# A change to a kernel

A Trainium2 kernel in Tile. Each change is traced through the code before it is run; then its result is given, and at the end why.

## The inputs

From the reference program:

~~~python
D_MODEL = 1024
BATCH = 1
SEQ = 256
DEPTH = 2
N_EVEN = (DEPTH + 1) // 2
N_ODD = DEPTH // 2
EPS = 1e-6
CONF_WIDTH = D_MODEL // 2
CONF_KERNEL = 31
LRU_WIDTH = D_MODEL // 2
LRU_HEADS = 8
LRU_HEAD_DIM = LRU_WIDTH // LRU_HEADS
LRU_CONV = 4
LRU_C = 8.0
AB_IN = 2 * CONF_WIDTH + 2 * LRU_WIDTH
AB_OUT = CONF_WIDTH + LRU_WIDTH
ML_HEADS = 8
ML_V_DIM = D_MODEL
ML_HEAD_V = ML_V_DIM // ML_HEADS
ML_HEAD_QK = ML_HEAD_V // 2
ML_QK_DIM = ML_HEADS * ML_HEAD_QK
ML_CHUNK = 64
ML_IN = 2 * ML_QK_DIM + 2 * ML_V_DIM + 2 * ML_HEADS
D_FF = int(math.ceil(8 * D_MODEL / 3 / 256)) * 256
GRID_W = 64
CTX_LEN = 256
N_Q_HEADS = 8
N_KV_HEADS = 2
GQA_GROUP = N_Q_HEADS // N_KV_HEADS
HEAD_DIM = 64
WINDOW = 128
ATT_BLOCK = 128
ROPE_BASE = 10000.0
Q_DIM = N_Q_HEADS * HEAD_DIM
KV_DIM = N_KV_HEADS * HEAD_DIM
SG_GROUPS = 8
SG_HEAD = 64
SG_WIDTH = SG_GROUPS * SG_HEAD
SG_CHUNK = 128
EVEN_IN = Q_DIM + 2 * KV_DIM + 2 * SG_WIDTH
EVEN_MIX = Q_DIM + SG_WIDTH
CONV_WIDTH = D_MODEL
def setup_inputs(seed=0):
    out = dict(first_inputs(seed))
    for name, value in second_inputs(seed + 1).items():
        if name != "x":
            out[name + "_2"] = value
    return out
def setup_inputs(seed=0):
    import zlib
    import numpy as np
    out = dict(_drawn_inputs(seed))
    spreads = {}
    factors = {'lru_b_a': 8.0,
     'lru_b_x': 8.0,
     'ctx_2': 6.314,
     'c_ctx_2': 2.826,
     'b_ada_2': 2.928,
     'g_norm2_2': 3.016,
     'attn_sink_2': 8.0,
     'g_sgu_2': 6.092,
     'b_spatial_2': 6.629,
     'b_router_group_2': 8.0,
     'b_router_expert_2': 8.0}
    for name, (base, spread) in spreads.items():
        noise = np.random.default_rng([zlib.crc32(name.encode()), seed]).standard_normal(out[name].shape)
        drawn = base * np.exp(spread * noise) if base else spread * noise
        out[name] = __import__('jax').numpy.asarray(drawn.astype(out[name].dtype))
    for name, factor in factors.items():
        out[name] = (out[name] * factor).astype(out[name].dtype)
    return out
~~~

## The kernel

This version passes the check below. Parts that the changes do not touch are left out, as marked.

~~~python
from contextlib import ExitStack, contextmanager
import numpy as np
import concourse.bass as bass
import concourse.tile as tile
from concourse import mybir
from concourse._compat import with_exitstack
from concourse.bass import ds
F32 = mybir.dt.float32
F32R = mybir.dt.float32r
U32 = mybir.dt.uint32
AF = mybir.ActivationFunctionType
ALU = mybir.AluOpType
AX = mybir.AxisListType
PSUM = bass.MemoryType.PSUM
S = 256
D = 1024
# ... lines 17 to 19 left out
SLOT = 64
# ... lines 21 to 24 left out
LAST = 4
# ... lines 26 to 32 left out
NSPL = 4
KMID = 25
KEND = 28
ADAN = 10
ADA1 = 20
ADA3 = 44
PROV = 5
NPD = 7
# ... lines 41 to 48 stand in the diff
    a = w.reshape(8, 128, f // 128, 128).transpose(2, 1, 0, 3)
    return [a[i].reshape(128, 1024) for i in range(f // 128)]
def krows(w):
    return [w[i * 128:(i + 1) * 128] for i in range(w.shape[0] // 128)]
def halves(w):
    r = []
    for h in range(2):
        for i in range(0, w.shape[0], 256):
            a = w[i:i + 256, 512 * h:512 * h + 512]
            r.append(a.reshape(2, 128, 512).transpose(1, 0, 2).reshape(128, 1024))
    return r
PCOLS = {}
# ... lines 61 to 71 left out
for _name, _w in [
    ("ident", 128), ("tri", 128), ("iota", 65),
    ("mlmask", 256), ("ma", 128), ("mb", 128), ("rc", 256), ("rs", 256), ("perm", 128),
# ... lines 75 to 77 left out
NCST = _n
BROW = {"post_mix0": 0, "post_ffn0": 1, "post_mix1": 2, "post_ffn1": 3, "ml_vb": 4, "ml_ob": 5,
        "head_g": 6, "g_final": 7, "g_sgu": 8, "c": 9, "cctx": 10, "rb": 11}
def consts():
    f = np.float32
    c = np.zeros((128, NCST), f)
# ... lines 84 to 99 left out
    put("rs", np.tile(np.sin(ang.astype(np.float64)), (2, 1)))
# ... lines 101 to 109 left out
def host_layout(inp):
# ... lines 111 to 125 left out
    for b, taps in TAPS:
        d = np.zeros((128, 8, 128), f)
        for j, k in enumerate(taps):
            d[i, j, i] = g["conf_conv_w"][0, k, 128 * b:128 * b + 128]
        st.append(d.reshape(128, 1024))
        if b == 3 and taps[0] == 0:
            st.append(np.concatenate([bd(g["lru_w_a"]), bd(g["lru_w_x"])], axis=1))
# ... lines 133 to 152 left out
    st.append(np.zeros((128, 1024), f))
# ... lines 154 to 220 left out
class K:
    def __init__(self, ctx, tc, A, out):
        self.ctx, self.tc, self.A, self.out = ctx, tc, A, out
        nc = self.nc = tc.nc
        self.const = ctx.enter_context(tc.tile_pool(name="const", bufs=1))
        self.sm = ctx.enter_context(tc.tile_pool(name="sm", bufs=4))
# ... lines 227 to 233 left out
        self.n_cst = CST["mlmask"][0]
# ... lines 235 to 241 left out
        self.slots, self.held, self.sps = [], [], []
# ... lines 243 to 251 left out
    def banks(self, **n):
        with ExitStack() as es:
            for name, k in n.items():
                setattr(self, name, es.enter_context(self.tc.tile_pool(name=name, bufs=k, space=PSUM)))
            yield
# ... lines 257 to 262 left out
    def ring(self, es, n, side=None):
        self.n_pool += 1
        pool = es.enter_context(self.tc.tile_pool(name=f"ring{self.n_pool}", bufs=n, **({"side": side} if side else {})))
        self.slots = [pool] * n + self.slots
        es.callback(lambda: setattr(self, "slots", [p for p in self.slots if p is not pool]))
    def hold(self, es, n):
        old, self.slots = self.slots, []
        if n:
            self.ring(es, n, "right")
        self.held, self.slots = self.held + self.slots, old
    def slot(self, slots=None):
        slots = self.slots if slots is None else slots
        pool = slots.pop(0)
        slots.append(pool)
        return pool.tile([128, WT], F32, name="w")
    def cs(self, name):
        o, w = CST[name]
        if o >= self.n_cst:
            o -= self.n_cst
            return self.cst2[:, o:o + w]
# ... lines 283 to 286 left out
    def brow(self, name, n=D):
        t = self.brp.tile([128, D], F32, name="brow")
        i = BROW[name]
        self.nc.scalar.dma_start(t[:, :n], self.A["brow"][i:i + 1, :n].to_broadcast([128, n]))
# ... lines 291 to 293 left out
    def raw_w(self):
        i = self.n_w
        self.n_w += 1
        if i % 2 == 0:
            self.cur_w = self.slot()
            self.last_w = self.nc.sync.dma_start(self.cur_w, self.A["wst"][i // 2])
        return self.cur_w[:, (i % 2) * 1024:(i % 2) * 1024 + 1024]
    def split(self, w):
        n = w.shape[-1]
        sp = self.sps.pop(0)
        self.sps.append(sp)
# ... lines 305 to 308 left out
        with ExitStack() as es:
            if 0 <= self.fine < FINE - EARLY:
                for i in self.gates:
                    es.enter_context(self.tc.issue_after(i.ins))
            self.split_parts(hi, lo, w, n, step)
        return hi, lo
    def split_parts(self, hi, lo, w, n, step):
        for i in range(0, n, step):
            c = slice(i, i + step)
            self.nc.scalar.activation(hi[:, c], w[:, c], AF.Copy)
            self.nc.vector.tensor_sub(lo[:, c], w[:, c], hi[:, c].bitcast(F32))
    def split_to(self, hi, lo, v, eng=None):
        if eng == "v":
            self.nc.vector.tensor_copy(hi, v)
        else:
            self.nc.scalar.activation(hi, v, AF.Copy)
        return self.nc.vector.tensor_sub(lo, v, hi.bitcast(F32))
    def mm(self, *a, **k):
        self.nc.tensor.matmul(*a, **k)
    def bank(self):
        return self.ps.tile([128, 512], F32, name="ps")
    def ws(self, xT, w=None, bank=None):
# ... lines 331 to 333 left out
        o = (bank or self.bank)()[:, :S]
        xh, xl = xT
        for k in range(8):
            self.mm(o, hi[:, k], xh[:, k], start=(k == 0), stop=False)
            self.mm(o, hi[:, k], xl[:, k], start=False, stop=False)
            self.mm(o, lo[:, k], xh[:, k], start=False, stop=(k == 7))
        return o
    def acc4(self):
        return [[self.pa.tile([128, 512], F32, name="pa") for _ in range(2)] for _ in range(2)]
# ... lines 343 to 347 left out
    def ts(self, acc, y, first, last):
        ps = self.passes(y)
        for t in range(2):
            self.ts_t(acc, ps, t, first, last)
    def ts_t(self, acc, ps, t, first, last):
        c = slice(t * 128, t * 128 + 128)
        for i, (lhs, rhs) in enumerate(ps):
            for h in range(2):
                self.mm(acc[t][h], lhs[:, c], rhs[:, h * 512:h * 512 + 512], start=first and i == 0,
                        stop=last and i == len(ps) - 1)
    def acc2(self):
        return [self.pa.tile([128, 512], F32, name="pa") for _ in range(2)]
    def half(self, xT, acc=None):
        acc = acc or self.acc2()
# ... lines 362 to 366 left out
    def half_t(self, acc, xT, w, kp, t):
        c = slice(t * 128, t * 128 + 128)
        for i in range(2):
            k = 2 * kp + i
            rh, rl = (v[:, 512 * i:512 * i + 512] for v in w)
            self.mm(acc, xT[0][:, k, c], rh, start=(k == 0), stop=False)
            self.mm(acc, xT[0][:, k, c], rl, start=False, stop=False)
            self.mm(acc, xT[1][:, k, c], rh, start=False, stop=(k == 7))
    def norm_half(self, acc, *args, **kw):
        ws = []
        def between(*xT):
            for kp in range(4):
                ws.append(self.next_w())
# ... lines 380 to 384 left out
    def ts_last(self, acc, ys, finish, first=False):
        ps = [self.passes(y) for y in ys]
        n = len(ys) - 1
        for t in range(2):
            for i, p in enumerate(ps):
                self.ts_t(acc, p, t, first and i == 0, i == n)
            finish(t)
    def rstd(self, ss, n, w=1):
        nc = self.nc
        ms = self.sm.tile([128, 16], F32, name="ms")
        nc.vector.tensor_scalar(ms[:, :w], ss, 1.0 / n, EPS, op0=ALU.mult, op1=ALU.add)
        rs = self.sm.tile([128, 16], F32, name="rs")
        nc.gpsimd.tensor_tensor(rs[:, :w], ms[:, :w], self.mhalf[:, :w], op=ALU.pow)
        return rs[:, :w]
    def sumsq(self, v):
        j = self.wk.tile([128, 512], mybir.dt.bfloat16, name="junk", bufs=2)
# ... lines 401 to 413 stand in the diff
        nc = self.nc
        ms = self.sm.tile([128, 1], F32, name="ms2")
        nc.vector.tensor_scalar(ms, ss[:, 0:1], ss[:, 1:2], EPS, op0=ALU.add, op1=ALU.add)
        rs = self.sm.tile([128, 1], F32, name="rs2")
        self.last_pow = nc.gpsimd.tensor_tensor(rs, ms, self.mhalf[:, 0:1], op=ALU.pow)
        return rs
    def xhalf(self, x, t):
        return [x[:, t, 0:512], x[:, t, 512:1024]]
    def xn(self):
        return self.xnp.tile([128, 2, D], F32, name="xn")
    def hi_lo(self, pool):
        return [pool.tile([128, 8, S], F32R, name=n) for n in ("xTh", "xTl")]
    def norm_T(self, x, xn, gcol, shcol=None, xT=None, banks=None, rs=None, between=None):
# ... lines 427 to 429 left out
        banks = banks or [self.pa.tile([128, 512], F32, name="pa") for _ in range(4)]
        def evict(k, c):
            o = 256 * (k % 2)
            p = banks[k // 2][:, o + c.start:o + c.stop]
            if shcol is None:
                i = nc.scalar.activation(hi[:, k, c], p, AF.Copy, scale=gcol(k))
                j = nc.vector.scalar_tensor_tensor(lo[:, k, c], p, gcol(k), hi[:, k, c].bitcast(F32),
                                                   op0=ALU.mult, op1=ALU.subtract)
            else:
                v = self.wk.tile([128, S], F32, name="hm")[:, c]
# ... lines 440 to 442 left out
        for t in range(2):
            c = slice(128 * t, 128 * t + 128)
            r = rs[t] if rs else self.rstd2(self.meansq(self.xhalf(x, t)))
            with ExitStack() as es:
                if between and t == 0:
                    es.enter_context(self.ahead())
                nc.vector.tensor_scalar(xn[:, t], x[:, t], r, None, op0=ALU.mult)
                for k in range(8):
                    o = 256 * (k % 2) + 128 * t
                    nc.tensor.transpose(banks[k // 2][:, o:o + 128], xn[:, t, k * 128:k * 128 + 128], self.ident)
# ... lines 453 to 469 left out
    def post(self, acc, g):
        nc = self.nc
        self.xrs, self.early = [None, None], None
        def finish(t):
            ss = self.meansq(acc[t])
            tmp = self.wk.tile([128, 2, 512], F32, name="ptmp", bufs=self.n_tmp)
            for h in range(2):
                nc.vector.tensor_mul(tmp[:, h], acc[t][h], g[:, 512 * h:512 * h + 512])
            rs = self.rstd2(ss)
            self.add_x(t, tmp, rs)
        return finish
    def add_x(self, t, tmp, rs=None):
        nc = self.nc
        ss = self.sm.tile([128, 2], F32, name="xss")
        for h in range(2):
            x = self.x[:, t, 512 * h:512 * h + 512]
            if rs is None:
# ... lines 487 to 493 stand in the diff
        if name in self.taps:
            self.nc.sync.dma_start(self.taps[name], ap)
def phase_ab(self):
    nc, tc = self.nc, self.tc
    with ExitStack() as es:
        es.enter_context(self.banks(ps=4, pa=4))
        p = es.enter_context(tc.tile_pool(name="ab", bufs=1))
        w2 = es.enter_context(tc.tile_pool(name="ab2", bufs=2))
# ... lines 502 to 504 left out
        o, _ = PCOLS["lam"]
# ... lines 506 to 515 left out
        xT = self.norm_T(self.x, self.xn(), lambda k: self.pcol("g_mix", k))
# ... lines 517 to 527 left out
        for c in range(4):
            pr = self.ws(xT)
            nc.scalar.activation(rec[:, c, 4:], pr, AF.Identity, bias=self.pcol("ab_b", 12 + c))
# ... lines 531 to 534 left out
        pz = [self.bank() if n < 31 else None for n in n_dve]
        def conv_pe(taps):
            for c, ks in taps:
                d = self.raw_w().rearrange("p (k c) -> p k c", k=8)
                for j, k in enumerate(ks):
                    self.mm(pz[c][:, :S], d[:, j], y[:, c, 2 + k:2 + k + S], start=(k == n_dve[c]), stop=(k == 30))
# ... lines 541 to 545 left out
        for c in range(4):
# ... lines 547 to 551 left out
            for j, dst, b in ((0, r, "lru_ba"), (1, ii, "lru_bx")):
                ps = self.ps.tile([128, 512], F32, name="ps")
                self.mm(ps[:, :S], lrug[:, j, c], xr[:, c], start=True, stop=True)
# ... lines 555 to 575 left out
        for k in range(1, 31):
            for c in dv:
                if k < n_dve[c]:
                    with ExitStack() as order:
                        if k >= KMID:
                            order.enter_context(tc.issue_after(mid.ins))
                        if k >= KEND:
                            order.enter_context(tc.issue_after(end.ins))
# ... lines 584 to 591 left out
        ps = self.ps.tile([128, 512], F32, name="ps")
        for c in range(4):
            self.mm(ps[:, :S], ob, z[:, c], start=(c == 0), stop=(c == 3))
# ... lines 595 to 598 left out
        pv = self.bank()
        for t in range(2):
            for c in range(4):
                self.mm(pv[:, t:t + 1], sq[:, c, 128 * t:128 * t + 128], ones, start=(c == 0), stop=(c == 3))
# ... lines 603 to 606 left out
        ps = self.bank()
        for t in range(2):
            self.mm(ps[:, 128 * t:128 * t + 128], sd[:, t:t + 1].to_broadcast([128, 128]), self.ident,
                    start=True, stop=True)
        for c in range(4):
            nc.vector.tensor_mul(z[:, c], z[:, c], ps[:, :S])
            nc.scalar.activation(z[:, c], z[:, c], AF.Silu, scale=self.pcol("cln_g", c), bias=self.pcol("cln_b", c))
        self.cond()
        acc = self.acc4()
        yh, yl = xT
        ys = [(h[:, c],) for c in range(4)] + [(z[:, c],) for c in range(4 - NSPL)]
# ... lines 618 to 638 left out
def phase_ffn(self, l, tiles):
    nc, tc = self.nc, self.tc
    with ExitStack() as es:
        es.enter_context(self.banks(pa=4, ps=4))
        p = es.enter_context(tc.tile_pool(name="ffn", bufs=1))
        adap = es.enter_context(tc.tile_pool(name="adap", bufs=1))
        w2 = es.enter_context(tc.tile_pool(name="ffn2", bufs=3))
        gpost = self.brow(f"post_ffn{l}")
        xT = self.norm_T(self.x, self.xn(), lambda k: self.pcol("g_ffn", 8 * l + k), rs=self.xrs)
        acc = self.acc4()
# ... lines 649 to 667 left out
        for c in range(0, NC, 2):
            ys = gate_up(c)
# ... lines 670 to 677 left out
        ys = (before[1] + prev[1])[4 - LAST:]
# ... lines 679 to 684 left out
def phase_ml(self):
    nc, tc = self.nc, self.tc
    with ExitStack() as es:
        first = es.enter_context(ExitStack())
        first.enter_context(self.banks(ps=4, pn=2, pa=2))
        w2 = es.enter_context(tc.tile_pool(name="ml2", bufs=2))
# ... lines 691 to 693 left out
        acc = [self.bank() for _ in range(2)]
# ... lines 695 to 709 left out
        o_, _ = PCOLS["ml_gb"]
# ... lines 711 to 719 left out
        o2, _ = PCOLS["ml_qkb"]
# ... lines 721 to 744 left out
        ps = self.ps.tile([128, 512], F32, name="ps")
# ... lines 746 to 752 left out
        ss = p.tile([128, 2, 8], F32, name="hss")
        f = p.tile([128, 2, 8], F32, name="f")
        mask = self.cs("mlmask")
        def norms(c):
# ... lines 757 to 763 left out
            rs = self.rstd(sm[:, 2].rearrange("p t h -> p (t h)"), 128, 8).rearrange("p (t h) -> p t h", t=2)
# ... lines 765 to 800 left out
        es.enter_context(self.banks(ps=4, pa=4))
        yh, yl = xT
        acc = self.acc4()
# ... lines 804 to 820 left out
        ps = self.ps.tile([128, 512], F32, name="ps")
# ... lines 822 to 832 left out
def ada(self, p, tiles, n=3):
    nc = self.nc
    o = PCOLS["bada"][0]
    with self.background():
        cb = self.cb
        for i in tiles:
# ... lines 839 to 841 left out
            ctx = l == 0 and i < 16
# ... lines 843 to 855 left out
def gain(self, gname, l, sc):
    o, _ = PCOLS[gname]
# ... lines 858 to 862 left out
        ps = self.ps.tile([128, 512], F32, name="ps")
# ... lines 864 to 868 left out
def kv(self, xT, off, rope, w2, parts="kv"):
    nc, kc, vc = self.nc, self.kc, self.vc
    if "k" in parts:
        ps = self.ws(xT)
# ... lines 873 to 880 left out
    if "v" in parts:
        ps = self.ws(xT)
        t = w2.tile([128, S], F32, name="vt")
        nc.scalar.activation(t, ps, AF.Copy)
        pt = self.bank()
# ... lines 886 to 888 left out
def ctx_setup(self, pool):
    nc = self.nc
    self.kvp = pool
    self.cst2 = pool.tile([128, NCST - self.n_cst], F32, name="cst2")
    nc.sync.dma_start(self.cst2, self.A["cst"][:, self.n_cst:])
    self.cb = pool.tile([128, 2, D], F32, name="cb")
    self.kc = pool.tile([128, 2, 2 * S], F32, name="kc")
# ... lines 896 to 903 left out
def ctx_norm(self, cp, cx):
# ... lines 905 to 907 left out
    o, _ = PCOLS["g_n1"]
    nc.vector.scalar_tensor_tensor(G, self.adax[:, 8:16], 1.0, self.pc[:, o:o + 8], op0=ALU.add, op1=ALU.mult)
    return self.norm_T(cx, cx, lambda k: G[:, k:k + 1], lambda k: self.adax[:, k:k + 1], xT=self.hi_lo(cp),
                       banks=[self.bank() for _ in range(4)])
def phase_even(self, tail):
    nc, tc = self.nc, self.tc
    yh, yl = self.xT
    if 1:
        with ExitStack() as es:
            es.enter_context(self.banks(ps=4, tp=1, pv=1, pa=2))
            w2 = es.enter_context(tc.tile_pool(name="ev2", bufs=2))
            p = es.enter_context(tc.tile_pool(name="ev", bufs=1))
            self.even_body(p, w2, yh, yl)
        tail()
        with self.banks(ps=4, pa=4):
            g1 = self.brp.tile([128, D], F32, name="brow")
            self.bcast_cols(self.adacol(0, "g1"), g1)
            self.moe_setup(0, self.mset)
            acc = self.acc4()
            order = (4, 5, 6, 7, 0, 1, 2, 3)
            for j, k in enumerate(order[:8 - LAST]):
# ... lines 929 to 931 left out
def even_body(self, p, w2, yh, yl):
    nc = self.nc
    wsp = self.wk.tile([128, 2, 512], F32, name="ptmp", bufs=self.n_tmp).rearrange("p a (h i) -> p (a h) i", h=4)
    nc.scalar.dma_start(wsp, self.A["wsp"].rearrange("p (h i) -> p h i", h=8))
    gsgu = self.brow("g_sgu", 512)
    nsink = p.tile([128, 8], F32, name="nsink")
    o, _ = PCOLS["sink"]
# ... lines 939 to 941 left out
    acc = [self.bank() for _ in range(2)]
    xT = self.norm_half(acc, self.x, self.xn(), lambda k: G1[:, k:k + 1], lambda k: sh[:, k:k + 1],
                        xT=self.hi_lo(p), rs=self.xrs,
                        banks=[self.pa.tile([128, 512], F32, name="pa"), self.pa.tile([128, 512], F32, name="pa"),
                               self.tp.tile([128, 512], F32, name="tp"), self.pv.tile([128, 512], F32, name="pv")])
    for i in range(ADA3, 48):
        for a in range(2):
            w = p.tile([128, D], F32, name="wa")
            nc.sync.dma_start(w, self.A["wada"][i][:, D * a:D * a + D])
            self.ada_col(w, 1, 2 * i - 48 + a, False, None)
    uz = self.xn().rearrange("p t (a d) -> p (t a) d", a=2)
    ug, z = uz[:, 0:2], uz[:, 2:4]
    for t in range(2):
# ... lines 955 to 958 left out
        rs = self.rstd(self.sumsq(z[:, t]), 512)
        nc.vector.scalar_tensor_tensor(z[:, t], z[:, t], rs, gsgu[:, :512], op0=ALU.mult, op1=ALU.mult)
    self.kv(xT, S, True, w2)
    qr = self.wk.tile([128, 2, 512], F32, name="ptmp", bufs=self.n_tmp).rearrange("p a (c s) -> p (a c) s", c=2)
# ... lines 963 to 969 left out
    acc = self.half(xT)
    for t in range(2):
        nc.scalar.activation(ug[:, t], acc[t], AF.Gelu)
    o, _ = PCOLS["bsp"]
    for hh in range(2):
        ps = self.bank()
        for i in range(4):
            h = 4 * hh + i
            self.mm(ps[:, 128 * i:128 * i + 128], wsp[:, h], z[:, :, 64 * h:64 * h + 64], start=True, stop=True)
        for i in range(4):
            h = 4 * hh + i
# ... lines 981 to 984 left out
def attend(self, q, c, mc, mk, nsink, w2, oh, ol):
# ... lines 986 to 989 left out
    for g in range(2):
        ps = self.bank()
        self.mm(ps, q, self.kc[:, g], start=True, stop=False)
        self.mm(ps[:, mc], self.ident, mk, start=False, stop=True)
# ... lines 994 to 1004 left out
    PT = w2.tile([128, 2, 4, 128], F32, name="PT")
    for g in range(2):
        pt = self.tp.tile([128, 512], F32, name="tp")
        for kb in range(4):
            nc.tensor.transpose(pt[:, 128 * kb:128 * kb + 128], P[:, g, 128 * kb:128 * kb + 128], self.ident)
        if g:
            nc.vector.tensor_copy(PT[:, g], pt.rearrange("p (k q) -> p k q", k=4))
        else:
            nc.scalar.activation(PT[:, g], pt.rearrange("p (k q) -> p k q", k=4), AF.Copy)
    po = self.pv.tile([128, 512], F32, name="pv")
    for kb in range(4):
        for g in range(2):
            r = slice(64 * g, 64 * g + 64)
            self.mm(po[r, 0:128], self.vc[:, kb, r], PT[:, g, kb], start=(kb == 0), stop=(kb == 3),
                    tile_position=(0, 64 * g))
    nc.scalar.activation(oh, po[:, 0:128], AF.Copy)
    nc.vector.tensor_sub(ol, po[:, 0:128], oh.bitcast(F32))
def gated_add(self, acc, g):
    nc = self.nc
    self.xrs, self.early = [None, None], None
    def finish(t):
        tmp = self.wk.tile([128, 2, 512], F32, name="ptmp", bufs=self.n_tmp)
        for h in range(2):
            nc.vector.tensor_mul(tmp[:, h], acc[t][h], g[:, 512 * h:512 * h + 512])
        self.add_x(t, tmp)
    return finish
def rope(self, ps, out, pool):
    nc = self.nc
    t = pool.tile([128, S], F32, name="rt")
    nc.scalar.activation(t, ps, AF.Copy)
    pp = self.ps.tile([128, 512], F32, name="ps")
    self.mm(pp[:, :S], self.cs("perm"), t, start=True, stop=True)
    u = pool.tile([128, S], F32, name="ru")
    nc.vector.tensor_mul(u, pp[:, :S], self.cs("rs"))
    nc.vector.tensor_mul(out, t, self.cs("rc"))
    nc.vector.tensor_add(out, out, u)
def phase_odd(self, tail):
# ... lines 1042 to 1048 stand in the diff
        G1 = self.gain("g_n1", 1, self.adacol(1, "sc1"))
        sh = self.adacol(1, "sh1")
        xT = self.norm_T(self.x, p.tile([128, 2, D], F32, name="yh"), lambda k: G1[:, k:k + 1], lambda k: sh[:, k:k + 1],
                         xT=self.hi_lo(q), rs=self.xrs)
        ring = q.tile([128, 2, S + 2], F32, name="yc")
        nc.vector.memset(ring[:, :, 0:1], 0.0)
# ... lines 1055 to 1057 left out
        for c in range(8):
            cg = self.ws(xT)
            t = cgv[:, c % 2, 0]
            nc.scalar.activation(t, cg, AF.Copy)
# ... lines 1062 to 1074 left out
        g1 = p.tile([128, D], F32, name="g1")
        self.bcast_cols(self.adacol(1, "g1"), g1)
        self.moe_setup(1, self.mset)
        acc = self.acc4()
# ... lines 1079 to 1085 left out
def moe_setup(self, l, p):
    nc = self.nc
    G2 = p.tile([128, 8], F32, name="G2")
    o, _ = PCOLS["g_n2"]
# ... lines 1090 to 1093 left out
    nc.sync.dma_start(wr, self.A["wr"][l].rearrange("p (k e) -> p k e", k=8))
    rb = p.tile([128, 36], F32, name="rb")
    i = BROW["rb"]
    nc.sync.dma_start(rb, self.A["brow"][i:i + 1, 64 * l:64 * l + 36].to_broadcast([128, 36]))
    big = self.kvp.tile([128, 2, D], F32, name="cb")
    wrG = big[:, 0].rearrange("p (k e) -> p k e", k=8)
    nc.gpsimd.memset(wrG, 0.0)
    ps = self.bank()
    for k in range(8):
        nc.vector.tensor_scalar(wrG[:, k, 0:36], wr[:, k], G2[:, k:k + 1], None, op0=ALU.mult)
        self.mm(ps[:, 0:36], sh[:, k:k + 1].to_broadcast([128, 128]), wr[:, k], start=(k == 0), stop=(k == 7))
# ... lines 1105 to 1112 stand in the diff
    L = p.tile([128, 2, 36], F32, name="L")
    for t in range(2):
        raw = p.tile([128, D], F32, name="XT", bufs=2)
        for h in range(2):
            ps = self.bank()
            for k in range(4):
                c = 512 * h + 128 * k
                nc.tensor.transpose(ps[:, 128 * k:128 * k + 128], self.x[:, t, c:c + 128], self.ident)
            if t == 0:
                nc.scalar.activation(raw[:, 512 * h:512 * h + 512], ps, AF.Copy)
            else:
                nc.vector.tensor_copy(raw[:, 512 * h:512 * h + 512], ps)
        pl = self.pa.tile([128, 512], F32, name="pa")
        for k in range(8):
            self.mm(pl[:, 0:128], raw[:, 128 * k:128 * k + 128], wrG[:, k], start=(k == 0), stop=(k == 7))
        nc.vector.scalar_tensor_tensor(L[:, t], pl[:, 0:36], rs[t], rb, op0=ALU.mult, op1=ALU.add)
    x0 = p.tile([128, 2, D], F32, name="x0")
    for t in range(2):
        nc.scalar.activation(x0[:, t], self.x[:, t], AF.Copy)
# ... lines 1132 to 1147 left out
    em = p.tile([128, 2, 32], F32, name="em")
    nc.vector.tensor_add(em.rearrange("p t (g e) -> p t g e", g=4), el.rearrange("p t (g e) -> p t g e", g=4),
# ... lines 1150 to 1152 left out
    for t in range(2):
        nc.vector.max(top[:, t], em[:, t])
        nc.vector.max_index(ti[:, t], top[:, t], em[:, t])
# ... lines 1156 to 1158 left out
    A = p.tile([128, 2, 32], F32, name="As")
    for t in range(2):
        nc.vector.tensor_scalar(A0[:, t], i32, tf[:, t, 0:1], None, op0=ALU.is_equal)
    for t in range(2):
        nc.vector.scalar_tensor_tensor(A[:, t], i32, tf[:, t, 1:2], A0[:, t], op0=ALU.is_equal, op1=ALU.add)
    tri = self.cs("tri")
    pos = p.tile([128, 2, 32], F32, name="pos")
    pp = [self.ps.tile([128, 512], F32, name="ps") for _ in range(2)]
    self.mm(pp[0][:, 0:32], tri, A[:, 0], start=True, stop=True)
    self.mm(pp[1][:, 0:32], one.to_broadcast([128, 128]), A[:, 0], start=True, stop=False)
    self.mm(pp[1][:, 0:32], tri, A[:, 1], start=False, stop=True)
    for t in range(2):
        nc.vector.scalar_tensor_tensor(pos[:, t], pp[t][:, 0:32], 1.0, A[:, t], op0=ALU.add, op1=ALU.mult)
    W = p.tile([128, 2, 32], F32, name="Wt")
    fl = p.tile([1, 1], I32, name="flag")
    with self.background():
# ... lines 1175 to 1179 left out
        nc.scalar.activation(d, d, AF.Exp)
        nc.vector.tensor_scalar(w0, d, 1.0, None, op0=ALU.add)
        nc.vector.tensor_mul(w0, w0, gs)
        nc.vector.reciprocal(w0, w0)
        nc.vector.tensor_mul(w1, w0, d)
        for t in range(2):
# ... lines 1186 to 1262 stand in the diff
    e, q = 2 * pr + r % 2, r // 2
    w = self.slot(slots)
    if m < 2:
        src = self.A[("wg", "wu")[m]][l, e, 512 * q:512 * q + 512]
    else:
        src = self.A["wd"][l, e, 256 * q:256 * q + 256]
# ... lines 1269 to 1271 left out
def prefetch(self, l, n, slots=None):
    for _ in range(n):
        self.ready.append(self.load_expert(l, self.n_load, slots))
        self.n_load += 1
def expert_pair(self, l):
    while len(self.ready) < 4:
        self.prefetch(l, 1)
    w, self.ready = self.ready[:4], self.ready[4:]
    return [w[0::2], w[1::2]]
# ... lines 1281 to 1304 stand in the diff
                                            op0=ALU.is_equal, op1=ALU.mult)
            with self.background() if pr == 0 else ExitStack():
                for t in range(2):
                    for e in range(2):
                        j = 2 * pr + e
                        nc.vector.tensor_scalar(Pw[:, t, e], iota, pos[:, t, j:j + 1], W[:, t, j:j + 1],
                                                op0=ALU.is_equal, op1=ALU.mult)
            XT = p.tile([128, 8, 2 * SLOT], F32, name="XT", bufs=2)
# ... lines 1313 to 1319 stand in the diff
                        for k in range(4 * q, 4 * q + 4):
                            o = ps[:, 128 * (k % 4):128 * (k % 4) + 128]
                            for t in range(2):
                                self.mm(o, x0[:, t, 128 * k:128 * k + 128], P[:, t],
                                        start=(t == 0), stop=(t == 1))
                            if k % 2:
                                nc.scalar.activation(XT[:, k], o, AF.Identity, scale=G2[:, k:k + 1],
                                                     bias=sh[:, k:k + 1])
                            else:
                                nc.vector.tensor_scalar(XT[:, k], o, G2[:, k:k + 1], sh[:, k:k + 1],
                                                        op0=ALU.mult, op1=ALU.add)
                    for k in range(4 * q, 4 * q + 4):
                        for j in range(2):
# ... lines 1333 to 1345 stand in the diff
            for k in range(4):
                for h in range(2):
                    for j in range(2):
                        o = 1024 * (k % 2) + 512 * h
# ... lines 1350 to 1398 stand in the diff
def kernel_body(ctx: ExitStack, tc: tile.TileContext, A, out: bass.AP):
    k = K(ctx, tc, A, out)
    k.ada_setup()
    k.ring(ctx, R1)
    with ExitStack() as right:
        with ExitStack() as first:
            k.n_tmp = 2
            k.wk = first.enter_context(tc.tile_pool(name="wk", bufs=2))
            k.brp = first.enter_context(tc.tile_pool(name="brp", bufs=2))
            k.xT = k.hi_lo(first.enter_context(tc.tile_pool(name="xT", bufs=1)))
            k.splitting(first, SPA)
            more = first.enter_context(ExitStack())
            k.splitting(more, SPB)
            k.xnp = more.enter_context(tc.tile_pool(name="xn", bufs=1))
            k.ctx_setup(ctx.enter_context(tc.tile_pool(name="kvp", bufs=1, side="right")))
# ... lines 1414 to 1418 left out
            def tail():
                more.close()
                k.mset = right.enter_context(tc.tile_pool(name="mset", bufs=1, side="right"))
# ... lines 1422 to 1424 left out
                k.prefetch(0, R2A, k.held[R2Z:])
            k.phase_even(tail)
            k.prefetch(0, R1)
        k.hold(right, R2B)
        k.prefetch(0, R2B, k.held[-R2B:])
# ... lines 1430 to 1436 stand in the diff
            k.splitting(es, SPO)
            k.phase_odd(lambda: k.hold(right, R2D))
        k.prefetch(1, NPD)
        k.prefetch(1, R2D, k.held[:])
        k.prefetch(1, R1 + R2Z + R2A + R2B - NPD)
        k.slots += k.held
        k.phase_moe(1)
_OUT = ((1, S, D), "float32")
def kernel(**inputs):
# ... lines 1446 to 1448 left out
    arrays, A = {}, {}
    for name, a in host_layout(inputs).items():
        arrays[f"in_{name}_dram"] = a
        A[name] = nc.dram_tensor(f"in_{name}_dram", a.shape, mybir.dt.from_np(a.dtype), kind="ExternalInput").ap()
    out = nc.dram_tensor("out_0_dram", _OUT[0], mybir.dt.from_np(np.dtype(_OUT[1])), kind="ExternalOutput").ap()
    with tile.TileContext(nc) as tc:
        kernel_body(tc, A, out[0])
    r = _run(nc, [arrays], core_ids=[0])
    return r.results[0]["out_0_dram"]
~~~

## The check

Each version is built for the chip and then run in the instruction-level simulator with its race detector on. The run must end, and the outputs must be finite and agree with the reference within bounds. A version can fail by a data race, a semaphore race, a deadlock, NaN or inf, wrong values, a read of memory that it has not written, or a refusal by the build. The simulator fills memory that was never written with NaN and refuses most reads of bytes that still belong to an earlier tile. Tile gives a tile its slot at its first write; tiles of one tag take their slots in the order in which the code first writes them, while other ready work may be reordered; a deadlock over slots is found when the kernel is built. The race detector takes semaphore waits and drains, with what follows from them, as order. Queue order serves between TensorE's matmuls and transposes, except in the row-tile case below; on another engine it does not order a compute instruction's write after an earlier compute instruction's read, whatever the distance. It also counts as data races, when nothing orders them, two engines on one PSUM bank and 32-partition quadrant, reads included; two matmuls from different row tiles of one tiling mode into one bank and quadrant; and two Pool instructions in which different Q7 cores both read or both write the same 16 partitions, the cores being counted from each operand's start partition. A wait on an engine's compute instruction covers its earlier compute instructions. Most reads of SBUF or PSUM bytes last written under another tensor's name are refused, padding included.

## Change 1, to the kernel above

~~~diff
--- before.py
+++ after.py
@@ -41,8 +41,9 @@
 R2Z = 2
 R2A = 7
 R2B = 1
-R2C = 4
+R2C = 6
 R2D = 2
+BK = dict(pa=2, gu=2, ps=4)
 TAPS = [(3, range(i, min(i + 8, 31))) for i in range(0, 31, 8)] + [(2, range(i, i + 8)) for i in range(31 - 8 * NTAP, 31, 8)]
 def chunks(w):
     f = w.shape[1]
@@ -401,13 +402,13 @@
         ss = self.sm.tile([128, 2], F32, name="ss")
         self.nc.scalar.activation(j[:, :v.shape[-1]], v, AF.Square, accum_out=ss[:, 0:1])
         return ss[:, 0:1]
-    def meansq(self, hs, ss=None):
+    def meansq(self, hs, ss=None, junk=None):
         if ss is None:
             ss = self.sm.tile([128, 2], F32, name="ss")
         for h, v in enumerate(hs):
             if v is None:
                 continue
-            j = self.wk.tile([128, 512], mybir.dt.bfloat16, name="junk", bufs=2)
+            j = self.wk.tile([128, 512], mybir.dt.bfloat16, name="junk", bufs=2) if junk is None else junk
             self.nc.scalar.activation(j, v, AF.Square, scale=1.0 / 32, accum_out=ss[:, h:h + 1])
         return ss
     def rstd2(self, ss):
@@ -487,7 +488,7 @@
                 nc.vector.tensor_add(x, x, tmp[:, h])
             else:
                 nc.vector.scalar_tensor_tensor(x, tmp[:, h], rs, x, op0=ALU.mult, op1=ALU.add)
-            self.meansq([x, None] if h == 0 else [None, x], ss)
+            self.meansq([x, None] if h == 0 else [None, x], ss, tmp[:, h])
         self.xrs[t] = self.rstd2(ss)
         self.early = self.early or self.tc.cur_priority
     def tap(self, name, ap):
@@ -1042,7 +1043,7 @@
     nc, tc = self.nc, self.tc
     with ExitStack() as es:
         es.enter_context(self.banks(pa=4, ps=4))
-        p = es.enter_context(tc.tile_pool(name="od", bufs=1))
+        p = self.wk = es.enter_context(tc.tile_pool(name="od", bufs=1))
         inp = es.enter_context(ExitStack())
         q = inp.enter_context(tc.tile_pool(name="odi", bufs=1))
         cgv = self.kvp.tile([128, 2, 2 * S], F32, name="kc").rearrange("p i (j s) -> p i j s", j=2)
@@ -1105,8 +1106,9 @@
     nc.vector.tensor_add(rb, rb, ps[:, 0:36])
     g2 = big[:, 1]
     self.bcast_cols(self.adacol(l, "g2"), g2)
+    self.tmp = big[:, 0].rearrange("p (h d) -> p h d", h=2)
     self.router = G2, sh, wrG, rb, g2
-def route(self, l, p, w2):
+def route(self, l, p):
     nc, tc = self.nc, self.tc
     G2, sh, wrG, rb, _ = self.router
     rs = self.xrs
@@ -1186,77 +1188,70 @@
             nc.vector.scalar_tensor_tensor(W[:, t], i32, tf[:, t, 1:2], w1[:, t:t + 1].to_broadcast([128, 32]),
                                            op0=ALU.is_equal, op1=ALU.mult)
             nc.vector.scalar_tensor_tensor(W[:, t], A0[:, t], w0[:, t:t + 1], W[:, t], op0=ALU.mult, op1=ALU.add)
-        mx = w2.tile([128, 1], F32, name="mx")
+        mx = p.tile([128, 1], F32, name="mx")
         nc.vector.tensor_reduce(mx, pos, axis=AX.XY, op=ALU.max)
         pm = self.ps.tile([128, 512], F32, name="ps")
         nc.tensor.transpose(pm[0:1, 0:128], mx, self.ident)
-        m1 = w2.tile([1, 1], F32, name="m1")
+        m1 = p.tile([1, 1], F32, name="m1")
         nc.vector.tensor_reduce(m1, pm[0:1, 0:128], axis=AX.X, op=ALU.max)
         nc.vector.tensor_scalar(fl, m1, float(SLOT) + 0.5, None, op0=ALU.is_ge)
     return x0, rs, pos, W, fl
-def overflow(self, l, p, w2, x0, rs, pos, W, fl, hids, hTs):
+def overflow(self, l, p, x0, rs, pos, W, fl, y, hh, Ps):
     nc, tc = self.nc, self.tc
     G2, sh, _, _, g2 = self.router
     flag = nc.values_load(fl, min_val=0, max_val=1, skip_runtime_bounds_check_because="a comparison's result")
     with tc.If(flag):
-        wv = p.tile([128, 2, 32], F32, name="wov")
+        wv = p.tile([128, 2, 32], F32, name="em")
         nc.vector.tensor_scalar(wv, pos, float(SLOT) + 0.5, None, op0=ALU.is_ge)
         nc.vector.tensor_mul(wv, wv, W)
-        h2 = []
-        for h in range(2):
-            hk = w2.tile([128, 4, S], F32, name="y")
+        h2 = [y.rearrange("p (k s) -> p k s", k=4), self.tmp.rearrange("p h (k s) -> p (h k) s", k=2)]
+        for h, hk in enumerate(h2):
             for k in range(4):
                 c = 512 * h + 128 * k
-                xn = w2.tile([128, 2, 128], F32, name="PTm")
+                xn = p.tile([128, 2, 128], F32, name="PTm")
                 ps = self.bank()
                 for t in range(2):
                     nc.vector.tensor_scalar(xn[:, t], x0[:, t, c:c + 128], rs[t], None, op0=ALU.mult)
                     nc.tensor.transpose(ps[:, 128 * t:128 * t + 128], xn[:, t], self.ident)
                 j = 4 * h + k
                 nc.scalar.activation(hk[:, k], ps[:, :S], AF.Identity, scale=G2[:, j:j + 1], bias=sh[:, j:j + 1])
-            h2.append(hk)
         wd = tc.dram_tile([2, 128, 32], F32, name=f"wov{l}")
         for t in range(2):
             nc.sync.dma_start(wd[t], wv[:, t])
+        hid = Ps.rearrange("p i t s -> p (i t s)")
+        hT = hh[:, 0].rearrange("p (k s) -> p k s", k=4)
         with tc.For_i(0, NEXP, 1) as e:
-            wc = w2.tile([128, 2], F32, name="wc")
             for t in range(2):
-                nc.sync.dma_start(wc[:, t:t + 1], wd[t, :, ds(e, 1)])
-            gu = []
-            for nm in ("wg", "wu"):
-                ps = [self.ps.tile([128, 512], F32, name="ps") for _ in range(2)]
-                for q in range(4):
-                    w = p.tile([128, 2, 512], F32, name="XT", bufs=2)
-                    nc.sync.dma_start(w, self.A[nm][l, ds(e, 1), 256 * q:256 * q + 256].rearrange(
-                        "o (k p) f -> p (o k) f", p=128))
-                    for t in range(2):
+                wc = p.tile([128, 1], F32, name="wc", bufs=2)
+                nc.sync.dma_start(wc, wd[t, :, ds(e, 1)])
+                gu = []
+                for nm in ("wg", "wu"):
+                    ps = self.gu.tile([128, 512], F32, name="gu")
+                    for q in range(4):
+                        w = p.tile([128, 2, 512], F32, name="XT", bufs=2)
+                        nc.sync.dma_start(w, self.A[nm][l, ds(e, 1), 256 * q:256 * q + 256].rearrange(
+                            "o (k p) f -> p (o k) f", p=128))
                         for k in range(2):
                             j = 2 * q + k
-                            self.mm(ps[t], h2[j // 4][:, j % 4, 128 * t:128 * t + 128], w[:, k],
+                            self.mm(ps, h2[j // 4][:, j % 4, 128 * t:128 * t + 128], w[:, k],
                                     start=(j == 0), stop=(j == 7))
-                gu.append(ps)
-            hT = [hTs[:, t] for t in range(2)]
-            for t in range(2):
-                hid = hids[:, t]
-                nc.scalar.activation(hid, gu[0][t], AF.Silu)
-                nc.vector.tensor_mul(hid, hid, gu[1][t])
-                pt = self.ps.tile([128, 512], F32, name="ps")
+                    gu.append(ps)
+                nc.scalar.activation(hid, gu[0], AF.Silu)
+                nc.vector.tensor_mul(hid, hid, gu[1])
+                pt = self.bank()
                 for k in range(4):
                     nc.tensor.transpose(pt[:, 128 * k:128 * k + 128], hid[:, 128 * k:128 * k + 128], self.ident)
-                nc.scalar.activation(hT[t], pt.rearrange("p (k s) -> p k s", k=4), AF.Copy)
-            acc = self.acc4()
-            for q in range(4):
-                w = p.tile([128, 1024], F32, name="XT", bufs=2)
-                nc.sync.dma_start(w, self.A["wd"][l, ds(e, 1), 128 * q:128 * q + 128].rearrange("o p f -> p (o f)"))
-                for t in range(2):
+                nc.scalar.activation(hT, pt.rearrange("p (k s) -> p k s", k=4), AF.Copy)
+                acc = self.acc2()
+                for q in range(4):
+                    w = p.tile([128, 1024], F32, name="XT", bufs=2)
+                    nc.sync.dma_start(w, self.A["wd"][l, ds(e, 1), 128 * q:128 * q + 128].rearrange("o p f -> p (o f)"))
                     for h in range(2):
-                        self.mm(acc[t][h], hT[t][:, q], w[:, 512 * h:512 * h + 512], start=(q == 0), stop=(q == 3))
-            for t in range(2):
+                        self.mm(acc[h], hT[:, q], w[:, 512 * h:512 * h + 512], start=(q == 0), stop=(q == 3))
                 for h in range(2):
                     c = slice(512 * h, 512 * h + 512)
-                    tmp = self.wk.tile([128, 2, 512], F32, name="ptmp", bufs=self.n_tmp)[:, 0]
-                    nc.vector.scalar_tensor_tensor(tmp, acc[t][h], wc[:, t:t + 1], g2[:, c], op0=ALU.mult, op1=ALU.mult)
-                    nc.vector.tensor_add(self.x[:, t, c], self.x[:, t, c], tmp)
+                    nc.vector.scalar_tensor_tensor(hid, acc[h], wc, g2[:, c], op0=ALU.mult, op1=ALU.mult)
+                    nc.vector.tensor_add(self.x[:, t, c], self.x[:, t, c], hid)
 def load_expert(self, l, i, slots=None):
     pr, r = divmod(i, 12)
     m, r = divmod(r, 4)
@@ -1281,24 +1276,23 @@
 def phase_moe(self, l):
     nc, tc = self.nc, self.tc
     with ExitStack() as es:
-        es.enter_context(self.banks(ps=4, pa=4) if l == 0 else self.banks(pa=4, ps=4))
+        es.enter_context(self.banks(**BK))
         p = es.enter_context(tc.tile_pool(name="moe", bufs=1))
-        w2 = es.enter_context(tc.tile_pool(name="moe2", bufs=2))
         n = R2C - l * R2D
         self.ring(es, n)
         self.prefetch(l, n)
         G2, sh, _, _, g2 = self.router
-        x0, rs, pos, W, fl = self.route(l, p, w2)
+        x0, rs, pos, W, fl = self.route(l, p)
         iota = self.cs("iota")[:, 1:65]
         kvp = self.kvp
         Ps = kvp.tile([128, 4, 128], F32, name="vc").rearrange("p (i t) s -> p i t s", i=2)
-        hids = kvp.tile([128, 2, 2 * S], F32, name="kc")
-        hTs = kvp.tile([128, NCST - self.n_cst], F32, name="cst2")[:, 0:1024].rearrange("p (i k s) -> p i k s", i=2, k=4)
-        ys, pts = [], []
+        hh = kvp.tile([128, 2, 2 * S], F32, name="kc")
+        hid, hT = hh[:, 0], hh[:, 1].rearrange("p (k s) -> p k s", k=4)
+        y = kvp.tile([128, NCST - self.n_cst], F32, name="cst2")[:, 0:D]
         n_pair = NEXP // 2
         for pr in range(n_pair):
             P = Ps[:, pr % 2]
-            Pw = w2.tile([128, 2, 2, SLOT], F32, name="Pw")
+            Pw = p.tile([128, 2, 2, SLOT], F32, name="Pw")
             for t in range(2):
                 for e in range(2):
                     nc.vector.tensor_scalar(P[:, t, SLOT * e:SLOT * e + SLOT], iota, pos[:, t, 2 * pr + e:2 * pr + e + 1], rs[t],
@@ -1313,7 +1307,7 @@
             gu = []
             for m in range(2):
                 wt = self.expert_pair(l)
-                gu.append(self.ps.tile([128, 512], F32, name="ps"))
+                gu.append(self.gu.tile([128, 512], F32, name="gu"))
                 for q in range(2):
                     if m == 0:
                         ps = self.ps.tile([128, 512], F32, name="ps")
@@ -1333,13 +1327,11 @@
                             self.mm(gu[m][64 * j:64 * j + 64], XT[:, k, SLOT * j:SLOT * j + SLOT],
                                     wt[j][k // 4][:, 512 * (k % 4):512 * (k % 4) + 512],
                                     start=(k == 0), stop=(k == 7), tile_position=(0, 64 * j))
-            hid = hids[:, pr % 2]
             nc.scalar.activation(hid, gu[0], AF.Silu)
             nc.vector.tensor_mul(hid, hid, gu[1])
             pt = self.ps.tile([128, 512], F32, name="ps")
             for k in range(4):
                 nc.tensor.transpose(pt[:, 128 * k:128 * k + 128], hid[:, 128 * k:128 * k + 128], self.ident)
-            hT = hTs[:, pr % 2]
             nc.scalar.activation(hT, pt.rearrange("p (k s) -> p k s", k=4), AF.Copy)
             wt = self.expert_pair(l)
             py = [self.pa.tile([128, 512], F32, name="pa") for _ in range(2)]
@@ -1350,49 +1342,41 @@
                         self.mm(py[h][64 * j:64 * j + 64], hT[:, k, 64 * j:64 * j + 64],
                                 wt[j][k // 2][:, o:o + 512],
                                 start=(k == 0), stop=(k == 3), tile_position=(0, 64 * j))
-            y = w2.tile([128, D], F32, name="y")
             nc.vector.tensor_copy(y[:, 0:512], py[0])
             nc.scalar.activation(y[:, 512:], py[1], AF.Copy)
-            ys.append(y)
             pt = self.ps.tile([128, 512], F32, name="ps")
             for t in range(2):
                 nc.tensor.transpose(pt[:, 128 * t:128 * t + 128], Pw[:, t].rearrange("p a b -> p (a b)"), self.ident)
-            PT = w2.tile([128, 2, 128], F32, name="PTm")
+            PT = p.tile([128, 2, 128], F32, name="PTm")
             nc.scalar.activation(PT, pt[:, :S].rearrange("p (t s) -> p t s", t=2), AF.Copy)
-            pts.append(PT)
-            if pr % 2 == 1 or pr >= n_pair - 2:
-                self.combine(pts, ys, g2, pr == n_pair - 1)
-                ys, pts = [], []
+            self.combine(PT, y, g2, pr == n_pair - 1)
             if pr == PROV:
-                self.overflow(l, p, w2, x0, rs, pos, W, fl, hids, hTs)
+                self.overflow(l, p, x0, rs, pos, W, fl, y, hh, Ps)
         if l == 1:
-            self.final(p, w2)
+            self.final(p, x0)
     self.tap(f"moe{l}", self.x.rearrange("p t d -> p (t d)"))
-def combine(self, pts, ys, g2, last):
+def combine(self, PT, y, g2, last):
     nc = self.nc
     self.xrs, self.early = [None, None], None
     for t in range(2):
-        tmp = self.wk.tile([128, 2, 512], F32, name="ptmp", bufs=self.n_tmp)
+        tmp = self.tmp
         for h in range(2):
             c = slice(512 * h, 512 * h + 512)
             po = self.pa.tile([128, 512], F32, name="pa")
-            n = len(ys)
-            for i in range(n):
-                self.mm(po, pts[i][:, t], ys[i][:, c], start=(i == 0), stop=(i == n - 1))
+            self.mm(po, PT[:, t], y[:, c], start=True, stop=True)
             nc.vector.tensor_mul(tmp[:, h], po, g2[:, c])
             if not last:
                 nc.vector.tensor_add(self.x[:, t, c], self.x[:, t, c], tmp[:, h])
         if last:
             self.add_x(t, tmp)
-def final(self, p, w2):
+def final(self, p, o):
     nc = self.nc
     g = p.tile([128, D], F32, name="XT", bufs=2)
     i = BROW["g_final"]
     nc.sync.dma_start(g, self.A["brow"][i:i + 1].to_broadcast([128, D]))
     for t in range(2):
-        o = w2.tile([128, D], F32, name="y")
-        nc.vector.scalar_tensor_tensor(o, self.x[:, t], self.xrs[t], g, op0=ALU.mult, op1=ALU.mult)
-        nc.sync.dma_start(self.out[128 * t:128 * t + 128], o)
+        nc.vector.scalar_tensor_tensor(o[:, t], self.x[:, t], self.xrs[t], g, op0=ALU.mult, op1=ALU.mult)
+        nc.sync.dma_start(self.out[128 * t:128 * t + 128], o[:, t])
 for _f in (moe_setup, combine, load_expert, prefetch, expert_pair, route, overflow, phase_moe, final):
     setattr(K, _f.__name__, _f)
 @with_exitstack
@@ -1430,7 +1414,6 @@
         k.slots = k.held[:-R2B] + k.slots + k.held[-R2B:]
         k.held = []
         k.n_tmp = 1
-        k.wk = ctx.enter_context(tc.tile_pool(name="wk2", bufs=1))
         k.phase_moe(0)
         k.n_load = 0
         with ExitStack() as es:
~~~

### Trace

1. Hunks in order.
 - Constants: `R2C` 4 to 6; `BK = dict(pa=2, gu=2, ps=4)`.
 - `meansq` takes an optional `junk`; `add_x` passes `tmp[:, h]`.
 - `phase_odd`: `self.wk` becomes pool `od`.
 - `moe_setup`: `self.tmp` is a view of `big[:, 0]` (tag `cb`).
 - `route`: `mx`, `m1` move from `w2` to `p`.
 - `overflow`: `wv` under tag `em`, `h2` in `y` and `self.tmp`, `hid` in `Ps`, `hT` in `hh[:, 0]`, one token half at a time, PSUM tags `gu`, `pa`, `ps`.
 - `phase_moe`: no `w2`; single `hid`, `hT`, `y`, `Pw`, `PTm`; combine on each pair.
 - `combine`, `final`: `self.tmp` and `x0` as scratch.
 - `kernel_body`: pool `wk2` removed.

2. SBUF space. A slot `w` is WT columns; `raw_w` cuts it into two 1024-column halves and an expert load covers 512x512 or 256x1024 words, so WT is 2048 and a slot is 8192 bytes. Two more slots cost 16384. Freed from `w2`: `y` 2 x 4096 = 8192, one `Pw` 1024, one `PTm` 1024; `wov` gives 256. That is 10496, plus two small tiles saved. Freed from `wk2`: `ptmp` 4096, two `junk` 2048, `hm` 1024 = 7168. The total is 17664 against 16384, a saving of 1280 bytes in both MoE phases (the second has 6 - 2 = 4 slots where it had 2). In `phase_odd`, `od` gains `ptmp` and `hm`, 5120, against 7168 freed. Space closes.

3. PSUM. 2 + 2 + 4 = 8 banks, the eight that a partition has. Pair 0: `gu` takes two tiles, released after `nc.vector.tensor_mul(hid, hid, gu[1])`. `py` takes both `pa` banks; they are freed by the two copies into `y`. Could `po` deadlock on `pa`? `combine` needs one `pa` at a time, four in all, each released by its `tensor_mul`, and the first follows the `y` copies that free `py`. Route's `pl` takes one `pa` for each t. Pair 15 is the same. No cycle.

4. Column tiles in `gu`: j=0 writes partitions 0-63, j=1 writes 64-127, each with its own `start=(k == 0)`. The Trainium skill's PSUM page gives the zero region as bank x quadrants written, so one half's start leaves the other half's bits alone. Both use row position 0, so no row-tile conflict arises.

5. `self.wk` after `wk2` is gone. During `phase_moe(0)` it names a closed pool; who would allocate from it? `combine` uses `self.tmp`; `add_x` passes a non-None junk, so the `junk is None` arm is not evaluated; `overflow` no longer uses `ptmp`; `final` does not. In `phase_odd`, `norm_T` takes `hm` and `gated_add` takes `ptmp` from `od` with one buffer, the count `wk2` had. For `phase_moe(1)`, `od` is closed, with the same answer. Closed.

6. `meansq(..., tmp[:, h])`. The Square writes [128,512] F32 over `tmp[:, h]` after the DVE add has read it. The write-after-read is ACT after DVE on one tile, which the dependency tracking turns into a wait. `accum_out=ss[:, h:h+1]` is unchanged. In `combine`'s last pair, t=1 overwrites `tmp` after the t=0 Square, again tracked. Values are unaffected since the square output is never read.

7. `self.tmp` over `wrG`. Does pair 0 overwrite router weights still needed? The only reader of `wrG` is `self.mm(pl[:, 0:128], ..., wrG[:, k], ...)` in `route`, earlier in code on the same tile `cb`, so the DVE write waits for it. `g2 = big[:, 1]` is disjoint. `moe_setup(1)` makes a new `cb` and a new `self.tmp`, after phase 0's last use.

8. Single buffers. `hid = hh[:, 0]`, `hT = hh[:, 1]` as 4x128: pair 0 writes both, PE reads `hT[:, k, 64*j:...]`; pair 1 rewrites after those reads. `y` is columns 0:1024 of the `cst2` tile, both halves written before `combine` reads. Could an unwritten byte be read? `Pw` gets all four (t,e) blocks, `PT` all 256 columns, `P` both SLOT halves. None is found. `combine` with one pair is a single start/stop matmul over K = 128, and `x` sums the 16 pairs.

9. Does a constant in `cst2` get lost? `ident`, `tri`, `iota` lie ahead of `mlmask`, outside `cst2`. MoE's `iota` is safe. The replaced code also put its `hT` buffers into a tile of tag `cst2` at this place, so its owner changes at the same moment.

10. Ring order. Load order in phase 0 ends with the ring's six slots: `[pool] * n + self.slots`, then `prefetch(l, n)` rotates exactly n, so the oldest slot is at the front. Later loads occur only when `len(self.ready) < 4`; at most three loads are then unconsumed. A load therefore reuses a slot whose reader is already earlier in code. This holds for n = 6 and for n = 4 with `held` appended. Closing the ring filters its pool out. No wait cycle.

11. `overflow` at pair 5, after `combine`. `y` and `tmp` have had their last reads of pair 5; `h2[0]` is [128,4,256] and `h2[1]` merges (h k) with strides 512 and 256, giving four blocks of 256. j=0..3 use `y`, j=4..7 use `tmp`. `hid` is 512 columns of `Ps`; pair 5's P has been consumed by the gather matmuls. `hT = hh[:, 0]` replaces pair 5's `hid`, already transposed. Pair 6 rewrites P, hid, y and tmp whole, so nothing is expected to survive. With the If not taken, none of these is read stale either.

12. The loop, e=0, t=0: `wc` [128,1] arrives by DMA from `wd[0,:,0:1]`; the `wg` matmuls fill one `gu` over j=0..7, `wu` the other; Silu and multiply give `hid`; four transposes into one `ps`; copy to `hT`; q=0..3 accumulate into `acc2` (two `pa`). Then `hid` is overwritten as the product for h=0 and added to `x`, then h=1. Does that overwrite precede the transposes' reads? `acc` depends on `hT`, which depends on them, and the tile dependency covers it. t=1 reuses the same tiles in order. At e=31 it is the same. Each expert's weights are fetched twice, which changes only time. The one PSUM operand per DVE instruction meets the PSUM page's limit: `hid, gu[1]` and `acc[h], g2` each have one.

13. Tags. `wv` as `em` is [128,2,32], the same shape; the old `em` is last read in `route` by the printed lines `max` and `max_index`. `PTm` in `overflow` is [128,2,128], the shape of `PT`, whose last read was pair 5's `combine`. Whether a left-out line of `route` still names `w2`, or uses tag `mx`, cannot be seen; no printed line does.

14. `final`: `o = x0`, [128,2,1024]; its last reads are pair 15's gather matmuls. t=0 and t=1 write disjoint halves, each stored by its own DMA. `xrs` is set by `add_x` in the last `combine`. Legal and ordered.

15. Weighing. No fault follows from a printed line. The riskiest new access is `overflow` borrowing `Ps`, `hh`, `y` and `tmp` mid-stream; it closes on the complete rewrites at pair 6, such as `nc.vector.tensor_copy(y[:, 0:512], py[0])` with its ACT partner. Space is the next risk and closes by about 1.3 KB saved. The version should pass; remaining doubt lies in the left-out route lines.

Verdict before the run: it passes the check (chance of passing: 84 in 100).

### Result

The version passed the check.

## Why change 1 passed

A near version deadlocked:

~~~text
DeadlockException: Deadlock detected!
Tile XT_9056 (needed by I-9057, InstDMACopy from kernel.py::1250) is waiting for a slot of tag 'XT' (without tag= or offset=, a tile's tag is its name) of pool 'moe' (bufs=2); all of that tag's slots are held by XT_9044, XT_9050.
Tile pa_9042 (needed by I-9048, InstMatmult from kernel.py::328) is waiting for a slot of tag 'pa' (without tag= or offset=, a tile's tag is its name) of pool 'pa' (bufs=2); all of that tag's slots are held by pa_9040, pa_9041.
If the tiles on a line above must be live at the same time, raise bufs= for their tag or give some of them another tag.
  line 1442, in kernel: with tile.TileContext(nc) as tc:
~~~

From that version to this one:

~~~diff
--- before.py
+++ after.py
@@ -1219,43 +1219,38 @@
         for t in range(2):
             nc.sync.dma_start(wd[t], wv[:, t])
+        hid = Ps.rearrange("p i t s -> p (i t s)")
+        hT = hh[:, 0].rearrange("p (k s) -> p k s", k=4)
         with tc.For_i(0, NEXP, 1) as e:
-            wc = p.tile([128, 2], F32, name="wc")
             for t in range(2):
-                nc.sync.dma_start(wc[:, t:t + 1], wd[t, :, ds(e, 1)])
-            gu = []
-            for nm in ("wg", "wu"):
-                ps = [self.ps.tile([128, 512], F32, name="ps") for _ in range(2)]
-                for q in range(4):
-                    w = p.tile([128, 2, 512], F32, name="XT", bufs=2)
-                    nc.sync.dma_start(w, self.A[nm][l, ds(e, 1), 256 * q:256 * q + 256].rearrange(
-                        "o (k p) f -> p (o k) f", p=128))
-                    for t in range(2):
+                wc = p.tile([128, 1], F32, name="wc", bufs=2)
+                nc.sync.dma_start(wc, wd[t, :, ds(e, 1)])
+                gu = []
+                for nm in ("wg", "wu"):
+                    ps = self.gu.tile([128, 512], F32, name="gu")
+                    for q in range(4):
+                        w = p.tile([128, 2, 512], F32, name="XT", bufs=2)
+                        nc.sync.dma_start(w, self.A[nm][l, ds(e, 1), 256 * q:256 * q + 256].rearrange(
+                            "o (k p) f -> p (o k) f", p=128))
                         for k in range(2):
                             j = 2 * q + k
-                            self.mm(ps[t], h2[j // 4][:, j % 4, 128 * t:128 * t + 128], w[:, k],
+                            self.mm(ps, h2[j // 4][:, j % 4, 128 * t:128 * t + 128], w[:, k],
                                     start=(j == 0), stop=(j == 7))
-                gu.append(ps)
-            hT = [hh[:, t].rearrange("p (k s) -> p k s", k=4) for t in range(2)]
-            hid = Ps.rearrange("p i t s -> p (i t s)")
-            for t in range(2):
-                nc.scalar.activation(hid, gu[0][t], AF.Silu)
-                nc.vector.tensor_mul(hid, hid, gu[1][t])
-                pt = self.ps.tile([128, 512], F32, name="ps")
+                    gu.append(ps)
+                nc.scalar.activation(hid, gu[0], AF.Silu)
+                nc.vector.tensor_mul(hid, hid, gu[1])
+                pt = self.bank()
                 for k in range(4):
                     nc.tensor.transpose(pt[:, 128 * k:128 * k + 128], hid[:, 128 * k:128 * k + 128], self.ident)
-                nc.scalar.activation(hT[t], pt.rearrange("p (k s) -> p k s", k=4), AF.Copy)
-            acc = self.acc4()
-            for q in range(4):
-                w = p.tile([128, 1024], F32, name="XT", bufs=2)
-                nc.sync.dma_start(w, self.A["wd"][l, ds(e, 1), 128 * q:128 * q + 128].rearrange("o p f -> p (o f)"))
-                for t in range(2):
+                nc.scalar.activation(hT, pt.rearrange("p (k s) -> p k s", k=4), AF.Copy)
+                acc = self.acc2()
+                for q in range(4):
+                    w = p.tile([128, 1024], F32, name="XT", bufs=2)
+                    nc.sync.dma_start(w, self.A["wd"][l, ds(e, 1), 128 * q:128 * q + 128].rearrange("o p f -> p (o f)"))
                     for h in range(2):
-                        self.mm(acc[t][h], hT[t][:, q], w[:, 512 * h:512 * h + 512], start=(q == 0), stop=(q == 3))
-            for t in range(2):
+                        self.mm(acc[h], hT[:, q], w[:, 512 * h:512 * h + 512], start=(q == 0), stop=(q == 3))
                 for h in range(2):
                     c = slice(512 * h, 512 * h + 512)
-                    tmp = hid
-                    nc.vector.scalar_tensor_tensor(tmp, acc[t][h], wc[:, t:t + 1], g2[:, c], op0=ALU.mult, op1=ALU.mult)
-                    nc.vector.tensor_add(self.x[:, t, c], self.x[:, t, c], tmp)
+                    nc.vector.scalar_tensor_tensor(hid, acc[h], wc, g2[:, c], op0=ALU.mult, op1=ALU.mult)
+                    nc.vector.tensor_add(self.x[:, t, c], self.x[:, t, c], hid)
 def load_expert(self, l, i, slots=None):
     pr, r = divmod(i, 12)
~~~

Reason: the overflow loop's demand on the two-bank tag `pa`. `BK = dict(pa=2, gu=2, ps=4)` leaves two `pa` slots, while the replaced loop opened `acc = self.acc4()`, four `pa` tiles live at once; the passing kernel had `pa=4` there. The new loop runs one token half at a time: `acc = self.acc2()` takes two tiles, and both are freed by `scalar_tensor_tensor(hid, acc[h], wc, ...)` before `t=1` asks again.

The near version kept `acc4` over `q`, then `t`, then `h`. At `q=0`, `t=0` took `pa_9040` and `pa_9041`; the matmul for `t=1` needed `pa_9042` (I-9048). The first two are freed only by the reads after `q=3`. The `q=2` weight load (`XT_9056`) waits for `XT_9044` or `XT_9050`, likely the `q=0` and `q=1` slices, still owed to the blocked `t=1` matmuls. Tile found the cycle while building, so no program existed.

The rule comes from the message and the code: tiles live together must not outnumber their tag's slots. The gate and up products now take two `gu` tiles, the two that `BK` gives.

On a chip. No chip run of this version is shown, and a pass in the simulator leaves that open.

The trace in hindsight. The forecast was right. Step 12 holds the deciding fact, `acc2` (two `pa`), and step 3 gives the two banks; but the trace never joined them into the slot question for the overflow loop, and step 3 tested only pairs, `combine` and `pl`. The riskiest place it named, the borrowed tiles, is not where the near version broke.

Two steps are inexact, neither in a way that touches the verdict. Step 11 says that pair 6 leaves nothing behind, but pair 6 rewrites only `Ps[:, 0]`; `Ps[:, 1]`, which the overflow's `hid` also covers, is rewritten by pair 7, before it is read. Step 9 says that the `cst2` tag changes owner at the same moment, but a tile takes its slot at its first write: that was the `hT` copy, and is now the later copy into `y`. The sum 10496 + 7168 - 16384 = 1280 recounts. Step 13 rested on left-out `route` lines, and steps 2 and 5 on unseen lines that might allocate from `wk`; the pass settles these doubts for the build and the simulator.

To carry over. When a change cuts a PSUM pool's `bufs`, count in every loop using that tag, rare branches included, how many tiles are live before the first release; check too whether the release waits on a second small pool's loads.
